# A change to a kernel

A Trainium2 kernel in raw Bass for eight cores. Each change is traced through the code before it is run; then its result is given, and at the end why.

## The inputs

From the reference program:

~~~python
D_MODEL = 1024
BATCH = 8
SEQ = 2048
DEPTH = 1
MEM_LEN = 256
ATT_HEADS = 8
ATT_KV_HEADS = 2
ATT_HEAD_DIM = 64
ATT_WIDTH = ATT_HEADS * ATT_HEAD_DIM
ATT_KV_WIDTH = ATT_KV_HEADS * ATT_HEAD_DIM
WINDOW = 128
ATT_BLOCK = 128
ROPE_THETA = 500000.0
ROPE_DIM = ATT_HEAD_DIM // 4
HG_HEADS = 4
HG_DIM = 128
HG_WIDTH = HG_HEADS * HG_DIM
HG_CHUNK = 64
MIX_WIDTH = ATT_WIDTH + HG_WIDTH
IN_COLS = ATT_WIDTH + 2 * ATT_KV_WIDTH + 4 * HG_WIDTH
X_HEADS = 4
X_HEAD_DIM = D_MODEL // X_HEADS
FFN_HIDDEN = -(-8 * D_MODEL // (3 * 256)) * 256
RMS_EPS = 1e-6
def setup_inputs(seed: int = 0) -> dict:
    key = jax.random.key(seed)
    ks = jax.random.split(key, 20)
    f32 = jnp.float32
    def w(k, shape, fan_in):
        return jax.random.normal(k, shape, f32) * (fan_in ** -0.5)
    def gain(k, shape):
        return 1.0 + 0.02 * jax.random.normal(k, shape, f32)
    x = jax.random.normal(ks[0], (BATCH, SEQ, D_MODEL), f32)
    mem = jax.random.normal(ks[1], (BATCH, MEM_LEN, D_MODEL), f32)
    offset = jax.random.randint(ks[2], (BATCH, 1), 0, 4096, dtype=jnp.int32)
    positions = offset + jnp.arange(SEQ, dtype=jnp.int32)[None, :]
    return {
        'x': x,
        'mem': mem,
        'positions': positions,
        'norm_mix': gain(ks[3], (DEPTH, D_MODEL)),
        'w_in': w(ks[4], (DEPTH, D_MODEL, IN_COLS), D_MODEL),
        'att_sinks': 0.5 * jax.random.normal(ks[5], (DEPTH, ATT_HEADS), f32),
        'att_out_gain': gain(ks[6], (DEPTH, ATT_WIDTH)),
        'hg_lb_logits': 0.5 * jax.random.normal(ks[7], (DEPTH + 1, HG_WIDTH), f32),
        'hg_out_gain': gain(ks[8], (DEPTH, HG_WIDTH)),
        'w_out': w(ks[9], (DEPTH, MIX_WIDTH, D_MODEL), MIX_WIDTH),
        'norm_xattn': gain(ks[10], (DEPTH, D_MODEL)),
        'norm_mem': gain(ks[11], (DEPTH, D_MODEL)),
        'w_xq': w(ks[12], (DEPTH, D_MODEL, D_MODEL), D_MODEL),
        'w_xkv': w(ks[13], (DEPTH, D_MODEL, 2 * D_MODEL), D_MODEL),
        'w_xo': w(ks[14], (DEPTH, D_MODEL, D_MODEL), D_MODEL),
        'norm_ffn': gain(ks[15], (DEPTH, D_MODEL)),
        'w_gate_up': w(ks[16], (DEPTH, D_MODEL, 2 * FFN_HIDDEN), D_MODEL),
        'w_down': w(ks[17], (DEPTH, FFN_HIDDEN, D_MODEL), FFN_HIDDEN),
        'norm_final': gain(ks[18], (D_MODEL,)),
    }
~~~

## The kernel

This version passes the check below. Parts that the changes do not touch are left out, as marked.

~~~python
import numpy as np
import concourse.bass as bass
import concourse.mybir as mybir
from concourse.bass_utils import run_bass_kernel_spmd
F32 = mybir.dt.float32
BF16 = mybir.dt.bfloat16
I32 = mybir.dt.int32
AF = mybir.ActivationFunctionType
ALU = mybir.AluOpType
S = 2048
DM = 1024
G = 512
# ... lines 13 to 51 left out
    def tick(self, key=None):
        self.n += 1
        if key is not None:
            self.log[key] = self.n
        return self.sem, self.step
    def at(self, key):
        return self.sem, self.log.get(key, 0) * self.step
# ... lines 59 to 62 left out
        self.before = None
# ... lines 64 to 67 left out
    def take(self, key, after=None):
        after, self.before = after or self.before, key
        return self._event(("back", after))
    def fill(self, key, tally):
        self.log["full", key] = (tally.name, tally.n)
    def back(self, key, tally):
        self.log["back", key] = (tally.name, tally.n)
    def full(self, key):
        return self._event(("full", key))
# ... lines 77 to 82 left out
O_QKV = 143360
O_HG = 151552
O_HTF = O_HG + 16384
O_TAIL = O_HTF + 32768 + 1536
NSLOT = 22
RING0 = 16
def _alloc(nc):
    M = Mem()
    M.xT = nc.dram_tensor("xT", [DM, S], F32, kind="ExternalInput").ap()
    M.memT = nc.dram_tensor("memT", [DM, MEM], F32, kind="ExternalInput").ap()
    M.pos = nc.dram_tensor("pos", [128, S], I32, kind="ExternalInput").ap()
    M.wu = nc.dram_tensor("wu", [NU, 128, 1024], F32, kind="ExternalInput").ap()
    M.prm = nc.dram_tensor("prm", [128, NPRM], F32, kind="ExternalInput").ap()
    M.cst = nc.dram_tensor("cst", [128, 6 * 128], F32, kind="ExternalInput").ap()
    M.yT = nc.dram_tensor("yT", [DM, S], F32, kind="ExternalOutput").ap()
    M.kvs = nc.dram_tensor("kvs", [128, 16 * MEM], BF16).ap()
    M.yv = M.yT.rearrange("(c p) t -> p c t", p=128)
    M.xv = M.xT.rearrange("(c p) t -> p c t", p=128)
    M.mv = M.memT.rearrange("(c p) t -> p c t", p=128)
    base = (nc.sbuf_base + 63) // 64 * 64
    def at(name, off, shape, dt):
        return nc.alloc_sbuf_tensor_at(name, shape, dt, offset=base + off)
# ... lines 105 to 115 left out
    M.X = [at("X%d" % g, O_X + 16384 * g, [128, 8, G], F32) for g in range(NGRP)]
    M.W = at("W", O_W, [128, NSLOT, 1024], BF16)
    M.H1 = [at("H1%d" % i, O_H1 + 8192 * i, [128, 8, G], BF16) for i in range(2)]
    M.ATT = [at("ATT%d" % i, O_MIX + 4096 * i, [128, 4, G], BF16) for i in range(2)]
    M.REC = [at("REC%d" % i, O_MIX + 8192 + 4096 * i, [128, 4, G], BF16) for i in range(2)]
    M.QA = at("QA", O_QKV, [128, 4, G], BF16)
    M.KA = at("KA", O_QKV + 4096, [128, 2, G], BF16)
    M.VA = at("VA", O_QKV + 6144, [128, 8, 128], BF16)
    new = run(O_X + 3 * 16384, O_W)
    M.COS = new("COS", [128, G], F32)
    M.SIN = new("SIN", [128, G], F32)
    M.T1 = new("T1", [128, G], F32)
    M.T2 = new("T2", [128, G], F32)
    M.PT = [new("PT%d" % i, [128, G], BF16) for i in range(4)]
    M.E = [new("E%d" % i, [128, G], BF16) for i in range(2)]
    M.QC = [new("QC%d" % i, [128, G], BF16) for i in range(2)]
    new = run(O_HG, nc.sbuf_usable_end - base)
    M.TH = [new("TH%d" % i, [128, G], F32) for i in range(2)]
    M.SQ = [new("SQ%d" % i, [128, G], F32) for i in range(2)]
    M.LG = [new("LG%d" % i, [128, G], F32) for i in range(2)]
    M.EN = [new("EN%d" % i, [128, G], F32) for i in range(2)]
    M.RO = [new("RO%d" % i, [128, G], F32) for i in range(2)]
    M.SG = [new("SG%d" % i, [128, G], F32) for i in range(2)]
    M.VR = [new("VR%d" % i, [128, G], BF16) for i in range(2)]
    M.QT = [new("QT%d" % i, [128, G], BF16) for i in range(2)]
    M.KT = [new("KT%d" % i, [128, G], BF16) for i in range(2)]
    M.KD = [new("KD%d" % i, [128, G], BF16) for i in range(2)]
    M.ST = [new("ST%d" % i, [128, 128], F32) for i in range(4)]
    M.SC = [new("SC%d" % i, [128, 128], F32) for i in range(4)]
    M.SGB = [new("SGB%d" % i, [128, 7, 128], BF16) for i in range(2)]
    M.SGC = [new("SGC%d" % i, [128, 128], BF16) for i in range(4)]
    M.AT = [new("AT%d" % i, [128, 2, G], F32) for i in range(2)]
    M.RA = new("RA", [128, 256], F32)
    assert 2 * O_HTF == 2 * O_HG + 32768
    new = run(O_TAIL, nc.sbuf_usable_end - base)
    M.DEN = new("DEN", [128, G], F32)
    M.NQ = [new("NQ%d" % i, [128, G], BF16) for i in range(2)]
    M.NR = new("NR", [128, G], F32)
    M.CB = new("CB", [128, 6, 128], BF16)
    M.PRM = new("PRM", [128, NPRM], F32)
    M.RST = new("RST", [128, G], BF16)
    M.LBT = new("LBT", [128, 20], F32)
    M.ES = new("ES", [128, 4], F32)
    M.EB = new("EB", [128, 4], F32)
    M.AQ = at("AQ", O_HG + 7 * 2048, [128, 2, G], BF16)
    M.MEMX = at("MEMX", O_X, [128, 8, MEM], F32)
    M.KV = at("KV", O_X, [128, 16, MEM], BF16)
    M.MN = at("MN", O_X + 8192, [128, 8, MEM], BF16)
    M.MQ = at("MQ", O_X + 12288, [128, 8, MEM], BF16)
    M.XVT = at("XVT", O_MIX, [128, 8, MEM], BF16)
    M.XW = at("XW", O_QKV, [128, 2, 1024], BF16)
    M.XE = [[at("XE%d%d" % (i, k), O_QKV + 4096 + 2048 * i + 1024 * k, [128, G], BF16) for k in range(2)] for i in range(2)]
    M.XO = [at("XO%d" % i, O_HG + 8192 * i, [128, 8, G], BF16) for i in range(2)]
    M.HTF = [at("HTF%d" % g, O_HTF + 8192 * g, [128, 8, G], BF16) for g in range(NGRP)]
    M.HID = at("HID", O_H1, [128, 8, S], BF16)
# ... lines 171 to 177 stand in the diff
    M.IDENT = M.CB[:, 0, :]
    M.ONES = M.CB[:, 1, :]
    M.PSW = M.CB[:, 2, :]
    M.MCUR = M.CB[:, 3, :]
    M.MPREV = M.CB[:, 4, :]
    M.MBLK = M.CB[:, 5, :]
    return M
KIND = {"f": 0, "q": 1, "v": 2, "g": 3}
NHALF = 8
# ... lines 187 to 195 stand in the diff
    v = [("hv", 2 * hi), ("hv", 2 * hi + 1)]
    if hi == 7:
        xa, wo = [("xa", p) for p in range(8)], [("wout", 2, m) for m in range(4)]
        return [v[0], xa[0], [wo[0], xa[1]], v[1], xa[2], [wo[1], xa[3]], xa[4], [wo[2], xa[5]], xa[6], [wo[3], xa[7]]]
    if hi == 0:
        return [None, None, None, None, v[0], None, None, v[1], None, None]
    if hi == 2:
        kv = [("kv", p) for p in range(8)]
        return [kv[0], v[0], kv[1], kv[2], kv[3], v[1], kv[4], kv[5], kv[6], kv[7]]
    if k == 0:
        return [("wout", g - 2, m) for m in range(8)] + v
    q = [(x, g + 1) for x in QKV]
    return v + q[0:3] + [None] + q[3:7]
def works(hi, s):
    work = slots(hi)[s]
    return work if isinstance(work, list) else [work] if work else []
def ring_units(hi):
    lst = []
    for s in range(10):
        for work in works(hi, s):
            if work[0] == "kv":
                lst += [("kv", 2 * work[1] + k) for k in range(2)]
            elif work[0] == "xa":
                lst += [("xq", work[1] + k) for k in range(2 if work[1] % 2 == 0 else 0)]
            elif work[0] != "hv":
                lst.append(work)
    return lst
def _ring():
    lst = [(x, 0) for x in QKV[0:6]]
    for hi in range(NHALF):
        lst += ring_units(hi)
    return lst + [("wout", 2, m) for m in range(4, 8)] + [("xo", u) for u in range(6)] + [("wout", 3, m) for m in range(8)]
# ... lines 228 to 230 left out
def slot_of(key):
# ... lines 232 to 234 left out
    if key in (("xo", 6), ("xo", 7)):
        return NSLOT + key[1] - 6
    if key == ("q3", 0):
        return slot_of(("hg", "g", 3))
    if key in RINGPOS:
        return RINGPOS[key]
    return (RING0 + key[1]) % NSLOT
def held(s):
    return ("hg", {v: k for k, v in KIND.items()}[s // 2 % 4], 2 * (s // 8) + s % 2)
def unit_of(key):
    kind = key[0]
    if kind == "hg":
        return U_HG + 4 * key[2] + {"f": 0, "q": 1, "g": 2, "v": 3}[key[1]]
    if kind in QKV:
        return {"k": U_KA, "v": U_VA, "qr": U_QR, "q0": U_QA, "q1": U_QA + 1, "q2": U_QA + 2, "q3": U_QA + 3}[kind]
    return {"wout": U_WO, "kv": U_KV, "xq": U_XQ, "xo": U_XO, "ffn": U_FFN}[kind] + key[-1]
class Plan:
    def __init__(self, nc, book):
        self.T = {}
        for name in (
            "none",
            "pe_sum", "pe_proj", "pe_att", "pe_hg",
            "act_sq", "act_r", "act_copy", "act_exp", "act_gate", "act_sin", "act_set",
            "dve_h", "dve_x", "dve_rope", "dve_ang", "dve_mask", "dve_mix", "dve_scan", "dve_state", "dve_copy", "dve_set",
            "dve_gate", "dve_sq", "pool_state", "pool_sq",
        ):
            self.T[name] = Tally(nc, name, book)
        for name in ["in_prm", "in_cst", "in_pos", "in_mem", "out_y", "in_kr", "in_qr0", "in_qr1", "in_qr2", "in_qr3", "out_kv", "in_xk", "in_xv"] + ["in_x0%d" % c for c in range(8)] + ["in_x%s%d" % (s, k) for s in ("1", "0r", "2", "3s", "2r", "3") for k in range(2)]:
            self.T[name] = Tally(nc, name, book, 16)
        for i in range(NSLOT + 2):
            self.T["w%d" % i] = Tally(nc, "w%d" % i, book, 16)
        def bufs(name, n):
            return [Buf("%s%d" % (name, i), book, self.T) for i in range(n)]
        self.ps = bufs("ps", 8)
# ... lines 269 to 275 stand in the diff
        self.vr, self.qt, self.kt, self.kd = bufs("vr", 2), bufs("qt", 2), bufs("kt", 2), bufs("kd", 2)
        self.pt, self.e, self.qc = bufs("pt", 4), bufs("e", 2), bufs("qc", 1)[0]
        self.at, self.ra, self.den = bufs("at", 2), bufs("ra", 1)[0], bufs("den", 1)[0]
        self.att, self.rec = bufs("att", 2), bufs("rec", 2)
        self.qa, self.ka, self.va = bufs("qa", 1)[0], bufs("ka", 2), bufs("va", 2)
# ... lines 281 to 287 stand in the diff
        for b in self.bufs:
            b.before = None
    def dense(self, key):
        self.bank[key] = self.turn
        self.turn = (self.turn + 1) % 3
        return self.bank[key]
def swa_combos(n):
    return [(kt, gg) for kt in ([1] if n == 0 else [0, 1]) for gg in range(2)]
def hg_bank(i):
    return 5 - i % 2
def hg_obank(i):
    return 5 + i % 2
def hg_sbank(i):
    return 3 + 2 * (i % 2)
def _ffn_order(t):
    n = len(THIRDS[t])
    if t == 0:
        return [(0, 0), (0, 1), (0, 2), (1, 0), (1, 1), (1, 2), (0, 3), (1, 3)] + [(jj, g) for jj in range(2, n) for g in range(NGRP)]
    return [(jj, g) for jj in range(n) for g in range(NGRP)]
FIN = [(0, 0, G), (1, 0, G), (2, 0, G), (3, 0, G // 2), (3, G // 2, G // 2)]
FFN_ORDER = [_ffn_order(t) for t in range(3)]
FFN_BASE = [0, 24, 46]
def pe_program(nc, M, P):
    pe, T, PS = nc.tensor, P.T, P.ps
    ONES, IDENT, PSW = M.ONES, M.IDENT, M.PSW
    seen = set()
    def weight(key):
        s = slot_of(key)
        pe.wait_ge(*P.w[s].full(key))
        return M.W[:, s, :] if s < NSLOT else M.XW[:, s - NSLOT, :]
    def done(key, tally="pe_proj"):
        P.w[slot_of(key)].back(key, T[tally])
    def one_sum(tag, g, c, nq):
        b = c % nq
        pe.wait_ge(*P.nq[b].full((tag, g, c)))
        if c == 0:
            pe.wait_ge(*PS[3].take((tag, g)))
        pe.matmul(M.PS[3][:, :], lhsT=ONES, rhs=M.NQ[b][:, :], start=c == 0, stop=c == 7).then_inc(*T["pe_sum"].tick())
        P.nq[b].back((tag, g, c), T["pe_sum"])
        if c == 7:
            PS[3].fill((tag, g), T["pe_sum"])
    def sums(tag, g, nq):
        for c in range(8):
            one_sum(tag, g, c, nq)
    def half_sums(hi, cs):
        if hi in SUMS:
            tag, g = SUMS[hi]
# ... lines 335 to 351 stand in the diff
        pb = P.dense(key)
        for c in range(8):
            if (tag, g) not in seen:
                pe.wait_ge(*T["dve_h"].at((tag, c, g)))
            if c == 0:
                pe.wait_ge(*PS[pb].take(key))
            mm = pe.matmul(M.PS[pb][:, :], lhsT=w[:, c * 128:(c + 1) * 128], rhs=h[:, c, :], start=c == 0, stop=c == 7)
        seen.add((tag, g))
        mm.then_inc(*T["pe_proj"].tick(key))
        PS[pb].fill(key, T["pe_proj"])
    def proj_tokens(wkey, key, g):
        w = weight(wkey)
        pb = P.dense(key)
        h = M.H1[g % 2]
        pe.wait_ge(*PS[pb].take(key))
        for tt in range(4):
            for c in range(8):
                mm = pe.matmul(M.PS[pb][:, tt * 128:(tt + 1) * 128], lhsT=h[:, c, tt * 128:(tt + 1) * 128], rhs=w[:, c * 128:(c + 1) * 128],
                               start=c == 0, stop=c == 7)
        mm.then_inc(*T["pe_proj"].tick(key))
        PS[pb].fill(key, T["pe_proj"])
    def hg(kind, i):
        g, hd = divmod(i, 4)
        wkey = ("hg", kind, hd)
        if kind == "v":
            proj_tokens(wkey, ("h" + kind, i), g)
        else:
            proj(wkey, ("h" + kind, i), "n1", g, M.H1[g % 2])
        if g == NGRP - 1:
            done(wkey)
# ... lines 382 to 407 left out
    def wout(g, m):
        def full(c):
            if m > 0:
                return []
            return [T["dve_mix"].at(("att", c, g))] if c < 4 else [T["dve_mix"].at(("rec", 4 * g + c - 4))]
        proj_add(("wout", g, m), ("wout", g, m), lambda c: M.ATT[g % 2][:, c, :] if c < 4 else M.REC[g % 2][:, c - 4, :], full, 8)
        done(("wout", g, m))
        if m == 7:
            P.att[g % 2].back(g, T["pe_proj"])
            P.rec[g % 2].back(g, T["pe_proj"])
    def mem_sums():
        pe.wait_ge(*T["pool_sq"].at("mem"))
        pe.wait_ge(*PS[3].take(("mem", 0)))
        for c in range(8):
            mm = pe.matmul(M.PS[3][:, 0:MEM], lhsT=ONES, rhs=M.MQ[:, c, :], start=c == 0, stop=c == 7)
        mm.then_inc(*T["pe_sum"].tick())
        PS[3].fill(("mem", 0), T["pe_sum"])
# ... lines 425 to 437 left out
    def xa(p):
# ... lines 439 to 441 left out
        w = [weight(("xq", 2 * h + k)) for k in range(2)]
# ... lines 443 to 453 left out
        if part == 1:
            for k in range(2):
                done(("xq", 2 * h + k))
# ... lines 457 to 459 left out
    def xb(h):
        if h == 0:
            pe.wait_ge(*T["in_xv"].at(0))
        w = [weight(("xo", 2 * h + k)) for k in range(2)]
# ... lines 464 to 471 left out
        for k in range(2):
            done(("xo", 2 * h + k))
    def xo(g, m):
        key = ("xo", g, m)
# ... lines 476 to 480 left out
        for c in range(8):
            if m == 0:
                pe.wait_ge(*T["dve_mix"].at(("xo", g, c)))
# ... lines 484 to 488 left out
        if m == 7:
            P.xo[g % 2].back(g, T["pe_proj"])
# ... lines 491 to 493 left out
    def slot(hi, s):
        for work in works(hi, s):
            if work[0] == "hv":
                hg("v", work[1])
            elif work[0] == "wout":
                wout(*work[1:])
            elif work[0] == "kv":
                kv(work[1])
            elif work[0] == "xa":
# ... lines 503 to 562 left out
    def hg_SS(i):
# ... lines 564 to 566 left out
        pe.matmul(M.PS[sb][:, :], lhsT=ONES, rhs=M.KD[j][:, :], start=True, stop=True).then_inc(*T["pe_hg"].tick())
        PS[sb].fill(("ss", i), T["pe_hg"])
        P.kd[j].back(("o2", i), T["pe_hg"])
    def swa_sc(n, part):
# ... lines 571 to 584 left out
        if part == 1 and j == 0 and g > 0:
            P.ka[(g - 1) % 2].back(g - 1, T["pe_att"])
        if part == 1 and j == 3:
            P.qa.back(g, T["pe_att"])
    def swa_av(n):
        g, j = divmod(n, 4)
        if j == 0:
            pe.wait_ge(*P.va[g % 2].full(g))
# ... lines 593 to 602 left out
        if j == 0 and g > 0:
            P.va[(g - 1) % 2].back(g - 1, T["pe_att"])
        pe.wait_ge(*PS[7].take(("den", n)))
        for idx, (kt, gg) in enumerate(combos):
            mm = pe.matmul(M.PS[7][gg * 64:(gg + 1) * 64, :], lhsT=ONES[:, 0:64], rhs=M.PT[idx][:, :], start=idx // 2 == 0, stop=idx // 2 == last)
# ... lines 608 to 611 left out
    def att_sum(hp):
        pe.wait_ge(*PS[3].take(("att", hp)))
        pe.wait_ge(*P.en[1].full(("aq", hp)))
        for b in range(2):
            for hh in range(4):
                mm = pe.matmul(M.PS[3][:, b * 128:(b + 1) * 128], lhsT=ONES, rhs=M.AQ[:, b, hh * 128:(hh + 1) * 128], start=hh == 0, stop=hh == 3)
        mm.then_inc(*T["pe_att"].tick())
        PS[3].fill(("att", hp), T["pe_att"])
        P.en[1].back(("aq", hp), T["pe_att"])
    def half(hi):
        a, b, c, d = 2 * hi, 2 * hi + 1, 2 * hi - 2, 2 * hi - 1
        n0, n1 = 2 * hi, 2 * hi + 1
# ... lines 624 to 650 left out
        swa_sc(n0, 0)
# ... lines 652 to 655 left out
        swa_sc(n0, 1)
# ... lines 657 to 660 left out
        swa_av(n0)
# ... lines 662 to 673 left out
    def x_scores(n):
# ... lines 675 to 677 left out
        for kt in range(2):
# ... lines 679 to 681 left out
            for c in range(8):
                if ("n2", g) not in seen:
                    pe.wait_ge(*T["dve_h"].at(("n2", c, g)))
# ... lines 685 to 688 left out
            seen.add(("n2", g))
            mm.then_inc(*T["pe_proj"].tick(key))
            PS[pb].fill(key, T["pe_proj"])
        if h == 3:
            P.h1[g % 2].back(("n2", g), T["pe_proj"])
# ... lines 694 to 696 left out
    def x_den(n):
        pe.wait_ge(*P.xt[n % 2].full(n))
        pe.wait_ge(*PS[3].take(("xd", n)))
        pe.matmul(M.PS[3][:, :], lhsT=ONES, rhs=M.XT[n % 2][:, :], start=True, stop=True).then_inc(*T["pe_att"].tick())
        P.xt[n % 2].back(n, T["pe_att"])
        PS[3].fill(("xd", n), T["pe_att"])
    def x_fill(n, k):
        g, h = ITEMS[n]
        if g == 0:
            wout(3, 2 * h + k)
        else:
            xo(g - 1, 2 * h + k)
    pe.wait_ge(*T["in_cst"].at(0))
    sums("n1", 0, 4)
    for x in QKV:
        qkv(x, 0)
        if x == "v":
            swap("k", 0)
        if x == "q0":
            swap("qr", 0)
    for hi in range(NHALF):
        half(hi)
    hg("g", 14)
    hg_T(14)
    wout(2, 4)
    wout(2, 5)
    hg_U(14)
    hg_A(14)
    wout(2, 6)
    hg_T(15)
    wout(2, 7)
    hg_A(15)
    hg("g", 15)
    x_scores(0)
    hg_U(15)
    hg_O(14)
    xb(0)
    hg_O(15)
    xb(1)
    att_sum(7)
    hg_SS(14)
    xb(2)
    hg_SS(15)
    xb(3)
# ... lines 741 to 746 stand in the diff
        if n in XSUMS:
            x_sum(*XSUMS[n])
    for m in range(8):
        xo(3, m)
        if m == 5:
            x_sum("n3", 2)
    def down(t, m, g, nj):
        wkey = ("ffn", FFN_BASE[t] + 2 * nj + m)
        proj_add(wkey, ("hid", t, m, g), lambda c: M.HID[:, c, g * G:(g + 1) * G], lambda c: [T["dve_mix"].at(("hid", t, c, g))] if m == 0 else [], nj)
        if g == NGRP - 1:
            done(wkey)
    def fin_down(p, m):
        g, t0, n = FIN[p]
        wkey, key = ("ffn", FFN_BASE[2] + 2 * len(THIRDS[2]) + m), ("fin", p, m)
        w = weight(wkey)
        pb = P.dense(key)
        for c in range(len(THIRDS[2])):
            if m == 0:
                pe.wait_ge(*T["dve_mix"].at(("hid", 2, c, g)))
            if c == 0:
                pe.wait_ge(*PS[pb].take(key))
            mm = pe.matmul(M.PS[pb][:, 0:n], lhsT=w[:, c * 128:(c + 1) * 128], rhs=M.HID[:, c, g * G + t0:g * G + t0 + n], start=c == 0, stop=c == len(THIRDS[2]) - 1)
        mm.then_inc(*T["pe_proj"].tick(key))
        PS[pb].fill(key, T["pe_proj"])
        if p == len(FIN) - 1:
            done(wkey)
    def fin_sums(p, cs):
        n = FIN[p][2]
        for c in cs:
            pe.wait_ge(*P.fq[c].full((p, c)))
            if c == 0:
                pe.wait_ge(*PS[3].take(("fin", p)))
            pe.matmul(M.PS[3][:, 0:n], lhsT=ONES, rhs=M.FQ[c][:, 0:n], start=c == 0, stop=c == 7).then_inc(*T["pe_sum"].tick())
            P.fq[c].back((p, c), T["pe_sum"])
            if c == 7:
                PS[3].fill(("fin", p), T["pe_sum"])
    pair = 0
    for t, J in enumerate(THIRDS):
        last_jj = [max(i for i, (x, _) in enumerate(FFN_ORDER[t]) if x == jj) for jj in range(len(J))]
        for k, (jj, g) in enumerate(FFN_ORDER[t]):
            for r in range(2):
# ... lines 788 to 790 left out
                for c in range(8):
                    if t == 0 and jj == 0 and r == 0:
                        pe.wait_ge(*T["dve_h"].at(("n3", c, g)))
# ... lines 794 to 801 left out
            if t == 0 and (jj, g) == (0, 2):
                x_sum("n3", 3)
# ... lines 804 to 817 left out
def act_program(nc, M, P):
    act, T, PS = nc.scalar, P.T, P.ps
    def root(key, pb, buf, dst, ncol, inv_n, after=None):
# ... lines 821 to 827 left out
    def square(tag, g, c, nq, src, ready, ncol=G, after=None):
        b = c % nq
        act.wait_ge(*ready)
        act.wait_ge(*P.nq[b].take((tag, g, c), after))
        act.activation(out=M.NQ[b][:, 0:ncol], in_=src, func=AF.Square).then_inc(*T["act_sq"].tick((tag, g, c)))
        P.nq[b].fill((tag, g, c), T["act_sq"])
# ... lines 834 to 837 left out
    def half_squares(hi, cs):
# ... lines 839 to 841 left out
        for c in cs:
            if tag == "n1":
                square(tag, g, c, 2, M.X[min(g, 2)][:, c, :], x_ready(g, c))
            else:
                square(tag, g, c, 2, M.X[g][:, c, :], T["dve_x"].at(("wout", g, c)))
    def copy_out(dst, key, pcols=G, src=None):
# ... lines 848 to 851 left out
    def qc_copy(x, g):
        pb = P.bank[x, g]
        if x in ("q0", "q1", "q2", "q3"):
            if x == "q0":
                act.wait_ge(*P.qa.take(g))
            copy_out(M.QA[:, int(x[1]), :], (x, g))
            return
        if x == "k":
            act.wait_ge(*P.ka[g % 2].take(g, g - 2))
# ... lines 861 to 867 left out
    def va_copy(g):
        act.wait_ge(*P.va[g % 2].take(g, g - 2))
        copy_out(M.VA[:, 4 * (g % 2):4 * (g % 2) + 4, :].rearrange("p a b -> p (a b)"), ("v", g))
        P.va[g % 2].fill(g, T["act_copy"])
# ... lines 872 to 917 left out
    def hg_o2(i):
# ... lines 919 to 921 left out
        act.activation(out=M.KD[j][:, :], in_=M.PS[xb][:, :], func=AF.Square).then_inc(*T["act_sq"].tick(("o2", i)))
        P.kd[j].fill(("o2", i), T["act_sq"])
# ... lines 924 to 942 left out
    def att_sq(hp):
        act.wait_ge(*P.at[hp % 2].full(hp))
        act.wait_ge(*P.en[1].take(("aq", hp)))
        act.activation(out=M.AQ[:, :, :], in_=M.AT[hp % 2][:, :, :], func=AF.Square).then_inc(*T["act_sq"].tick())
        P.en[1].fill(("aq", hp), T["act_sq"])
    def att_root(hp):
        root(("att", hp), 3, P.ra, M.RA, 256, 1.0 / 512)
    def norm_root(tag, g):
        root((tag, g), 3, P.nr, M.NR, MEM if tag == "mem" else G, 1.0 / DM)
    def slot(hi, s):
        for work in works(hi, s):
            if work[0] == "hv":
                hg_v(work[1])
            elif work[0] == "v":
                va_copy(work[1])
            elif work[0] == "kv":
                kv_copy(work[1])
            elif work[0] == "xa":
                xa_copy(work[1])
            elif work[0] != "wout":
                qc_copy(*work)
    def kv_copy(p):
        if p % 2 == 0:
            copy_out(M.KV[:, 2 * p:2 * p + 2, :].rearrange("p a b -> p (a b)"), ("kv", p))
    def xa_copy(p):
        h, b = p // 2, 2 * (p % 2)
        s = ASLOT[2 * b]
        if h == 0:
            for k in range(2):
                act.wait_ge(*P.w[s + k].take("a", held(s + k)))
        pb = P.bank["xa", h, b]
        act.wait_ge(*PS[pb].full(("xa", h, b)))
        act.copy(out=M.W[:, s:s + 2, h * MEM:(h + 1) * MEM], in_=M.PS[pb][:, :].rearrange("p (a b) -> p a b", a=2)).then_inc(*T["act_copy"].tick(("xa", h, b)))
        PS[pb].back(("xa", h, b), T["act_copy"])
    def xb_copy(h):
        for b in (0, 2):
# ... lines 979 to 992 stand in the diff
            act.wait_ge(*PS[pb].full(("xs", n, kt)))
            act.wait_ge(*P.xe[2 * (n % 2) + kt].take(n))
            act.activation(out=M.XE[n % 2][kt][:, :], in_=M.PS[pb][:, :], func=AF.Exp, scale=1.0 / 16).then_inc(*T["act_exp"].tick())
            PS[pb].back(("xs", n, kt), T["act_exp"])
            P.xe[2 * (n % 2) + kt].fill(n, T["act_exp"])
    def half(hi):
        a, b, c, d = 2 * hi, 2 * hi + 1, 2 * hi - 2, 2 * hi - 1
        n0, n1 = 2 * hi, 2 * hi + 1
        half_squares(hi, [0, 1])
        if hi > 0:
            hg_kdt(c)
        hg_tanh(a)
        hg_tanh(b)
        half_squares(hi, [2])
        hg_key(a)
        hg_silu("q", a)
        half_squares(hi, [3])
        if hi > 0:
            hg_kdt(d)
        hg_key(b)
        hg_silu("q", b)
        half_squares(hi, [4, 5])
        if hi > 0:
            hg_silu("g", c)
            half_squares(hi, [6, 7])
            att_sq(hi - 1)
            hg_silu("g", d)
        if hi == 1:
            norm_root(*SUMS[hi])
            hg_o2(c)
# ... lines 1023 to 1032 left out
        if hi in SUMS and hi != 1:
            norm_root(*SUMS[hi])
        slot(hi, 2)
        swa_exp(n0, 0)
        slot(hi, 3)
        hg_exp(a)
        swa_exp(n0, 1)
# ... lines 1040 to 1043 left out
        swa_den(n0)
# ... lines 1045 to 1053 left out
        if hi == 1:
            norm_root("mem", 0)
        swa_den(n1)
        slot(hi, 8)
        slot(hi, 9)
    act.wait_ge(*T["dve_set"].at("lb"))
    act.activation(out=M.LBT[:, 0:4], in_=M.LBT[:, 0:4], func=AF.Tanh, scale=0.5).then_inc(*T["act_set"].tick("lb"))
    act.activation(out=M.ES[:, :], in_=M.PRM[:, 58:62], func=AF.Exp).then_inc(*T["act_set"].tick("es"))
    act.activation(out=M.NR[:, 0:1], in_=M.PRM[:, 0:1], func=AF.Ln, scale=0.0, bias=1.0).then_inc(*T["act_set"].tick())
    for c in range(8):
        square("n1", 0, c, 4, M.X[0][:, c, :], x_ready(0, c))
    norm_root("n1", 0)
    sin_tables(0)
    for x in QKV:
        if x == "v":
            va_copy(0)
        else:
            qc_copy(x, 0)
    act.wait_ge(*T["dve_set"].at("lbt"))
    for hi in range(NHALF):
        half(hi)
    hg_silu("g", 14)
    hg_kdt(14)
    hg_kdt(15)
    att_sq(7)
    hg_silu("g", 15)
    x_exp(0)
    hg_o2(14)
    xb_copy(0)
    hg_o2(15)
    xb_copy(1)
    att_root(7)
    xb_copy(2)
    hg_root(14)
# ... lines 1088 to 1096 stand in the diff
        act.activation(out=M.DEN[:, :], in_=M.PS[3][:, :], func=AF.Ln).then_inc(*T["act_r"].tick(("lnx", n)))
        PS[3].back(("xd", n), T["act_r"])
# ... lines 1099 to 1115 stand in the diff
            pa = 4 + 2 * (pair % 2)
            act.wait_ge(*PS[pa].full((t, jj, g)))
            act.wait_ge(*P.gs[pair % 2].take((t, jj, g)))
            act.activation(out=M.GS[pair % 2][:, :], in_=M.PS[pa][:, :], func=AF.Silu).then_inc(*T["act_gate"].tick())
            PS[pa].back((t, jj, g), T["act_gate"])
            P.gs[pair % 2].fill((t, jj, g), T["act_gate"])
            pair += 1
            if t == 0 and (jj, g) == (0, 2):
                norm_root("n3", 3)
    def fin_squares(p, cs):
        g, t0, n = FIN[p]
        for c in cs:
            act.wait_ge(*T["dve_x"].at(("fin", p, c)))
            act.wait_ge(*P.fq[c].take((p, c)))
            act.activation(out=M.FQ[c][:, 0:n], in_=M.X[g][:, c, t0:t0 + n], func=AF.Square).then_inc(*T["act_sq"].tick())
            P.fq[c].fill((p, c), T["act_sq"])
    def fin_root(p):
        root(("fin", p), 3, P.nr, M.NR, FIN[p][2], 1.0 / DM)
    for p in range(len(FIN)):
        fin_squares(p, range(2))
        if p > 0:
            fin_root(p - 1)
        fin_squares(p, range(2, 8))
    fin_root(len(FIN) - 1)
def dve_program(nc, M, P):
    dve, T, PS = nc.vector, P.T, P.ps
    GCOL = {"n1": 0, "n2": 8, "mem": 16, "n3": 24, "fin": 32}
    def scaled(tag, g, cs, src, dst, ncol=G):
        if cs[0] == 0:
            dve.wait_ge(*P.nr.full((tag, g)))
        for c in cs:
# ... lines 1147 to 1149 left out
        if cs[-1] == 7:
            P.nr.back((tag, g), T["dve_h"])
    ALL = list(range(8))
    def half_norm(hi, cs):
# ... lines 1154 to 1156 left out
        if cs[0] == 0:
            dve.wait_ge(*P.h1[g % 2].take((tag, g)))
        scaled(tag, g, cs, M.X[min(g, 2)], M.H1[g % 2])
    def evict(dst, key, src=None):
# ... lines 1161 to 1179 left out
    def tables(g, step):
# ... lines 1181 to 1184 left out
        elif step == 1:
            dve.wait_ge(*t.at((g, 0)))
            dve.tensor_scalar(out=a, in0=a, scalar1=M.PRM[:, 56:57], scalar2=None, op0=ALU.mult).then_inc(*t.tick((g, 1)))
        elif step == 2:
            dve.wait_ge(*t.at((g, 1)))
            dve.tensor_copy(out=posi, in_=a).then_inc(*t.tick((g, 2)))
        elif step == 3:
            dve.wait_ge(*t.at((g, 2)))
            dve.tensor_copy(out=M.SIN[:, :], in_=posi).then_inc(*t.tick((g, 3)))
        elif step == 4:
            dve.wait_ge(*t.at((g, 3)))
            dve.tensor_tensor(out=M.SIN[:, :], in0=a, in1=M.SIN[:, :], op=ALU.subtract).then_inc(*t.tick((g, 4)))
            dve.tensor_scalar(out=a, in0=a, scalar1=0.25, scalar2=None, op0=ALU.add).then_inc(*t.tick((g, 5)))
        elif step == 5:
            dve.wait_ge(*t.at((g, 5)))
            dve.tensor_copy(out=posi, in_=a).then_inc(*t.tick((g, 6)))
        elif step == 6:
# ... lines 1202 to 1206 left out
    def rope(x, g):
# ... lines 1208 to 1220 left out
        dve.tensor_tensor(out=M.QC[1 if x == "k" else 0][:, :], in0=M.T1[:, :], in1=M.T2[:, :], op=ALU.add).then_inc(*t.tick((x, g)))
    def add_x(key, g, m):
        pb = P.bank[key]
        dve.wait_ge(*PS[pb].full(key))
        dve.tensor_tensor(out=M.X[g][:, m, :], in0=M.PS[pb][:, :], in1=M.X[g][:, m, :], op=ALU.add).then_inc(*T["dve_x"].tick(key))
        PS[pb].back(key, T["dve_x"])
    def wout(g, m):
# ... lines 1228 to 1230 left out
        pb = P.bank["wout", g, m]
        dve.wait_ge(*PS[pb].full(("wout", g, m)))
        dve.tensor_tensor(out=M.X[g][:, m, :], in0=M.PS[pb][:, :], in1=M.X[g][:, m, :], op=ALU.add).then_inc(*T["dve_x"].tick(("wout", g, m)))
        PS[pb].back(("wout", g, m), T["dve_x"])
# ... lines 1235 to 1241 left out
    def hg_rec(i, c0, c1):
        t, j, hd = T["dve_state"], i % 2, i % 4
        for c in range(c0, c1):
# ... lines 1245 to 1253 left out
            elif c >= 4:
                dve.wait_ge(*T["pool_state"].at((i, c - 4)))
            elif c == 0:
                dve.wait_ge(*T["pool_state"].at((i - 1, 6)))
            dve.scalar_tensor_tensor(out=dst[:, :], in0=src[:, :], scalar=decay,
                                     in1=M.PS[6 + c % 2][:, (c // 2) * 128:(c // 2 + 1) * 128], op0=ALU.mult, op1=ALU.add).then_inc(*t.tick((i, c)))
# ... lines 1260 to 1263 left out
    def hg_og(i):
        j, xb, hd = i % 2, hg_obank(i), i % 4
        dve.wait_ge(*T["act_sq"].at(("o2", i)))
        dve.wait_ge(*P.sg[j].full(i))
        dve.scalar_tensor_tensor(out=M.SG[j][:, :], in0=M.PS[xb][:, :], scalar=M.PRM[:, 44 + hd:45 + hd], in1=M.SG[j][:, :],
                                 op0=ALU.mult, op1=ALU.mult).then_inc(*T["dve_mix"].tick(("og", i)))
        PS[xb].back(("o", i), T["dve_mix"])
    def hg_out(i):
        g, hd = divmod(i, 4)
        j, t = i % 2, T["dve_mix"]
        dve.wait_ge(*P.ro[j].full(("ss", i)))
        dve.wait_ge(*t.at(("og", i)))
        if hd == 0:
            dve.wait_ge(*P.rec[g % 2].take(g))
        dve.tensor_tensor(out=M.REC[g % 2][:, hd, :], in0=M.SG[j][:, :], in1=M.RO[j][:, :], op=ALU.mult).then_inc(*t.tick(("rec", i)))
# ... lines 1279 to 1292 left out
    def hg_scan(i):
        j = i % 2
        dve.wait_ge(*T["act_gate"].at(("ln", i)))
        dve.tensor_tensor_scan(out=M.LG[j][:, :], data0=M.RST[:, :], data1=M.LG[j][:, :], initial=0.0, op0=ALU.mult,
                               op1=ALU.add).then_inc(*T["dve_scan"].tick(("b", i)))
# ... lines 1298 to 1307 left out
    def swa_att(n):
# ... lines 1309 to 1312 left out
        dve.tensor_tensor(out=M.AT[hp % 2][:, b, :], in0=M.PS[6][:, :], in1=M.DEN[:, :], op=ALU.mult).then_inc(*T["dve_mix"].tick(("at", n)))
        PS[6].back(("so", n), T["dve_mix"])
        P.den.back(n, T["dve_mix"])
        P.at[hp % 2].fill(hp, T["dve_mix"])
    def att_scale(hp, hh):
        g, k = divmod(hp, 2)
        if hh == 0:
            dve.wait_ge(*P.ra.full(("att", hp)))
            if k == 0:
                dve.wait_ge(*P.att[g % 2].take(g))
        dve.scalar_tensor_tensor(out=M.ATT[g % 2][:, hh, 256 * k:256 * (k + 1)].rearrange("p (a b) -> p a b", a=2),
                                 in0=M.AT[hp % 2][:, :, hh * 128:(hh + 1) * 128], scalar=M.PRM[:, 40 + hh:41 + hh],
                                 in1=M.RA[:, :].rearrange("p (a b) -> p a b", a=2), op0=ALU.mult, op1=ALU.mult).then_inc(*T["dve_mix"].tick(("att", hh, g)))
        if hh == 3:
            P.at[hp % 2].back(hp, T["dve_mix"])
            P.ra.back(("att", hp), T["dve_mix"])
    def slot(hi, s):
        for work in works(hi, s):
            if work[0] == "wout":
                wout(*work[1:])
            elif work[0] == "kv":
                kv_copy(work[1])
            elif work[0] == "xa":
# ... lines 1336 to 1340 left out
    def half(hi):
        a, b, c, d = 2 * hi, 2 * hi + 1, 2 * hi - 2, 2 * hi - 1
        n0, n1 = 2 * hi, 2 * hi + 1
        if hi > 0:
# ... lines 1345 to 1354 left out
            if hi == 1:
                half_norm(hi, ALL[0:4])
            hg_og(c)
            if hi == 1:
                half_norm(hi, ALL[4:8])
# ... lines 1360 to 1366 left out
        swa_mask(n0, 0)
        slot(hi, 3)
        slot_rope(hi, 2)
        swa_mask(n0, 1)
        hg_gate(a)
        slot(hi, 4)
        if hi != 1:
            half_norm(hi, ALL[0:2])
# ... lines 1375 to 1378 left out
        if hi != 1:
            half_norm(hi, ALL[2:4])
        swa_att(n0)
        swa_mask(n1, 1)
        slot(hi, 6)
        if hi != 1:
            half_norm(hi, ALL[4:6])
# ... lines 1386 to 1390 left out
        if hi != 1:
            half_norm(hi, ALL[6:8])
# ... lines 1393 to 1395 left out
        if hi == 1:
            scaled("mem", 0, ALL, M.MEMX, M.MN, MEM)
# ... lines 1398 to 1402 left out
    dve.memset(M.RST[:, :], 1.0).then_inc(*T["dve_set"].tick("one"))
    dve.wait_ge(*T["dve_set"].at("one"))
    dve.memset(M.RST[:, :].rearrange("p (c s) -> p c s", s=64)[:, :, 0], 0.0).then_inc(*T["dve_set"].tick("rst"))
    dve.wait_ge(*T["act_set"].at("lb"))
    for k, (s1, s2) in enumerate([(0.25, -0.25), (-0.25, 0.25)]):
        dve.tensor_scalar(out=M.LBT[:, 4 * k + 4:4 * k + 8], in0=M.LBT[:, 0:4], scalar1=s1, scalar2=s2, op0=ALU.mult, op1=ALU.add).then_inc(*T["dve_set"].tick("lbt"))
# ... lines 1409 to 1412 left out
    for c in ALL:
        dve.wait_ge(*T["in_x0%d" % c].at(0))
    scaled("n1", 0, ALL, M.X[0], M.H1[0])
# ... lines 1416 to 1421 left out
    wout(2, 4)
    wout(2, 5)
    hg_am(14)
    hg_rec(14, 0, 8)
    wout(2, 6)
    wout(2, 7)
# ... lines 1428 to 1432 left out
    xb_copy(0)
    hg_og(15)
    xb_copy(1)
    for hh in range(4):
        att_scale(7, hh)
    xb_copy(2)
    hg_out(14)
    xb_copy(3)
    hg_out(15)
    def x_fill(n, k):
        g, h = ITEMS[n]
        if g == 0:
            wout(3, 2 * h + k)
        else:
            add_x(("xo", g - 1, 2 * h + k), g - 1, 2 * h + k)
    def x_mul(n):
        g, h = ITEMS[n]
        dve.wait_ge(*P.den.full(("xd", n)))
        if h == 0:
            if n == 0:
                dve.wait_ge(*T["dve_mix"].at(("rec", 15)))
            dve.wait_ge(*P.xo[g % 2].take(g))
        for kt in range(2):
            dve.wait_ge(*P.xe[2 * (n % 2) + kt].full(n))
            dve.tensor_tensor(out=M.XO[g % 2][:, 2 * h + kt, :], in0=M.XE[n % 2][kt][:, :], in1=M.DEN[:, :], op=ALU.mult).then_inc(*T["dve_mix"].tick(("xo", g, 2 * h + kt)))
            P.xe[2 * (n % 2) + kt].back(n, T["dve_mix"])
        P.den.back(("xd", n), T["dve_mix"])
    def x_add(n):
        for kt in range(2):
            dve.wait_ge(*P.xe[2 * (n % 2) + kt].full(n))
# ... lines 1463 to 1512 stand in the diff
            pa = 4 + 2 * (pair % 2)
            dve.wait_ge(*PS[pa + 1].full((t, jj, g)))
            dve.wait_ge(*P.gs[pair % 2].full((t, jj, g)))
            if k == 0:
                dve.wait_ge(*T["pe_proj"].at(("xs", NIT - 1, 1) if t == 0 else ("hid", t - 1, 7, 3)))
            dve.tensor_tensor(out=M.HID[:, jj, g * G:(g + 1) * G], in0=M.PS[pa + 1][:, :], in1=M.GS[pair % 2][:, :],
                              op=ALU.mult).then_inc(*T["dve_mix"].tick(("hid", t, jj, g)))
            PS[pa + 1].back((t, jj, g), T["dve_mix"])
# ... lines 1521 to 1527 stand in the diff
            for m in range(8):
                for g in range(NGRP):
                    add_x(("hid", t, m, g), g, m)
    def fin_add(p, m):
        g, t0, n = FIN[p]
        key = ("fin", p, m)
        pb = P.bank[key]
        dve.wait_ge(*PS[pb].full(key))
        x = M.X[g][:, m, t0:t0 + n]
        dve.tensor_tensor(out=x, in0=M.PS[pb][:, 0:n], in1=x, op=ALU.add).then_inc(*T["dve_x"].tick(key))
        PS[pb].back(key, T["dve_x"])
    def fin_scaled(p, cs):
        g, t0, n = FIN[p]
        if cs[0] == 0:
            dve.wait_ge(*P.nr.full(("fin", p)))
        for c in cs:
            x = M.X[g][:, c, t0:t0 + n]
            dve.scalar_tensor_tensor(out=x, in0=x, scalar=M.PRM[:, GCOL["fin"] + c:GCOL["fin"] + c + 1], in1=M.NR[:, 0:n],
                                     op0=ALU.mult, op1=ALU.mult).then_inc(*T["dve_h"].tick(("fin", c, p)))
        if cs[-1] == 7:
            P.nr.back(("fin", p), T["dve_h"])
    for p in range(len(FIN)):
        for m in range(8):
            fin_add(p, m)
            if p >= 1 and m >= 4:
                fin_scaled(p - 1, ALL[2 * m - 8:2 * m - 6])
    fin_scaled(len(FIN) - 1, ALL)
def pool_program(nc, M, P):
    pool, T = nc.gpsimd, P.T
    def load(key, after=None):
# ... lines 1558 to 1560 left out
        dst = M.W[:, s, 0:n] if s < NSLOT else M.XW[:, s - NSLOT, 0:n]
# ... lines 1562 to 1586 left out
        for key in lst[0:6]:
# ... lines 1588 to 1591 left out
        for key in lst[6:8]:
# ... lines 1593 to 1598 left out
        for key in lst[8:]:
# ... lines 1600 to 1609 left out
    for m in range(4, 8):
        load(("wout", 2, m))
    for u in range(2):
        load(("xo", u))
    pool.wait_ge(*P.qa.take("xw", 3))
    for u in (6, 7):
        load(("xo", u))
    hg_states(14)
    for u in range(2, 6):
        load(("xo", u))
    hg_states(15)
    for m in range(8):
        load(("wout", 3, m))
    for v in range(6):
        load(("ffn", v))
    for v in range(6, len(FFN_UNITS)):
        s = slot_of(("ffn", v))
        load(("ffn", v), None if v >= NSLOT else "a" if s in ASLOT else "b")
def sp_program(nc, M, P):
    sp, T = nc.sync, P.T
    def x_load(name, g, src, k):
        sp.dma_start(out=M.X[g][:, 4 * k:4 * k + 4, :], in_=M.xv[:, 4 * k:4 * k + 4, src * G:(src + 1) * G]).then_inc(*T["in_x%s%d" % (name, k)].tick(0))
# ... lines 1632 to 1641 left out
    for c in range(8):
        sp.dma_start(out=M.X[0][:, c, :], in_=M.xT[c * 128:(c + 1) * 128, 0:G]).then_inc(*T["in_x0%d" % c].tick(0))
# ... lines 1644 to 1677 left out
    sp.wait_ge(*P.att[0].take("xv", 2))
    sp.dma_start(out=M.XVT[:, :, :].rearrange("p a b -> p (a b)"), in_=M.kvs[:, 2048:4096]).then_inc(*T["in_xv"].tick(0))
    for p, (g, t0, nt) in enumerate(FIN):
        n = 4 if nt == G else 2
        for k in range(0, 8, n):
            sp.wait_ge(*T["dve_h"].at(("fin", k + n - 1, p)))
            sp.dma_start(out=M.yv[:, k:k + n, g * G + t0:g * G + t0 + nt], in_=M.X[g][:, k:k + n, t0:t0 + nt]).then_inc(*T["out_y"].tick("all"))
# ... lines 1685 to 1687 left out
    M = _alloc(nc)
    P = Plan(nc, book)
# ... lines 1690 to 1702 left out
def _build_units(inp):
# ... lines 1704 to 1738 left out
    for i, (kind, t, idx) in enumerate(FFN_UNITS):
# ... lines 1740 to 1742 left out
        elif kind == "up":
# ... lines 1744 to 1813 left out
~~~

## The check

Each version is built for the chip and then run in the instruction-level simulator with its race detector on. The run must end, and the outputs must be finite and agree with the reference within bounds. A version can fail by a data race, a semaphore race, a deadlock, NaN or inf, wrong values, a read of memory that it has not written, or a refusal by the build. The simulator fills memory that was never written with NaN and refuses most reads of bytes that still belong to an earlier tile.

## Change 1, to the kernel above

~~~diff
--- before.py
+++ after.py
@@ -171,7 +171,7 @@
     M.GS = [at("GS%d" % i, O_QKV + 4096 + 2048 * i, [128, G], F32) for i in range(2)]
     M.NQ += [at("NQ%d" % (2 + i), O_TAIL - 2048 + 1024 * i, [128, G], BF16) for i in range(2)]
     M.XT = [at("XT%d" % i, O_TAIL - 2048 + 1024 * i, [128, G], BF16) for i in range(2)]
-    M.XQ = at("XQ", O_QKV, [128, 4, G], BF16)
+    M.XQ = [at("XQ0", O_QKV, [128, 4, G], BF16), at("XQ1", O_HTF + 3 * 8192, [128, 4, G], BF16)]
     M.FQ = [at("FQ%d" % c, O_HTF + 1024 * c, [128, G], BF16) for c in range(8)]
     M.PS = [nc.alloc_psum_tensor("PS%d" % i, [128, G], F32) for i in range(8)]
     M.PST = M.PS[4][:, :].bitcast(BF16)
@@ -187,9 +187,9 @@
 ITEMS = [(g, h) for g in range(NGRP) for h in range(4)]
 NIT = len(ITEMS)
 SUMS = {1: ("n1", 1), 2: ("n1", 2), 4: ("n1", 3), 7: ("n2", 0)}
-XSUMS = {1: ("n2", 1), 4: ("n2", 2), 7: ("n2", 3), 10: ("n3", 0), 14: ("n3", 1)}
-XNORM = {2: ("n2", 1), 5: ("n2", 2), 8: ("n2", 3), 11: ("n3", 0), 15: ("n3", 1)}
-XSQ = {n0 + q: (tag, g, q) for tag, g, n0 in (("n2", 1, 0), ("n2", 2, 2), ("n2", 3, 5), ("n3", 0, 8), ("n3", 1, 12)) for q in range(2)}
+XSUMS = {4: ("n2", 2), 7: ("n2", 3), 10: ("n3", 0), 14: ("n3", 1)}
+XNORM = {5: ("n2", 2), 8: ("n2", 3), 11: ("n3", 0), 15: ("n3", 1)}
+XSQ = {0: ("n2", 1), 3: ("n2", 2), 6: ("n2", 3), 9: ("n3", 0), 13: ("n3", 1)}
 QKV = ["k", "v", "qr", "q0", "q1", "q2", "q3"]
 def slots(hi):
     g, k = divmod(hi, 2)
@@ -269,7 +269,7 @@
         self.w = bufs("w", NSLOT + 2)
         self.h1 = bufs("h1", 2)
         self.nq = bufs("nq", 4)
-        self.xq, self.xt = bufs("xq", 1)[0], bufs("xt", 2)
+        self.xq, self.xt = bufs("xq", 2), bufs("xt", 2)
         self.nr = bufs("nr", 1)[0]
         self.th, self.sq, self.lg, self.en = bufs("th", 2), bufs("sq", 2), bufs("lg", 2), bufs("en", 2)
         self.ro, self.sg, self.fq = bufs("ro", 2), bufs("sg", 2), bufs("fq", 8)
@@ -281,7 +281,7 @@
         self.xe, self.xo, self.gs = bufs("xe", 4), bufs("xo", 2), bufs("gs", 2)
         self.bufs = (self.ps + self.w + self.h1 + self.nq + [self.nr] + self.th + self.sq + self.lg + self.en + self.ro + self.sg + self.fq
                      + self.vr + self.qt + self.kt + self.kd + self.pt + self.e + [self.qc] + self.at + [self.ra, self.den]
-                     + self.att + self.rec + [self.qa] + self.ka + self.va + self.xe + self.xo + self.gs + [self.xq] + self.xt)
+                     + self.att + self.rec + [self.qa] + self.ka + self.va + self.xe + self.xo + self.gs + self.xq + self.xt)
         self.bank = {}
         self.turn = 0
     def restart(self):
@@ -335,17 +335,10 @@
             for c in cs:
                 one_sum(tag, g, c, 2)
     def x_sum(tag, g):
-        early = (tag, g) == ("n2", 1)
         pe.wait_ge(*P.nq[0].full((tag, g, "x")))
         pe.wait_ge(*PS[3].take((tag, g)))
-        pe.matmul(M.PS[3][:, :], lhsT=ONES, rhs=M.NQ[0][:, :], start=True, stop=not early).then_inc(*T["pe_sum"].tick())
+        pe.matmul(M.PS[3][:, :], lhsT=ONES, rhs=M.NQ[0][:, :], start=True, stop=True).then_inc(*T["pe_sum"].tick())
         P.nq[0].back((tag, g, "x"), T["pe_sum"])
-        for c in range(4 if early else 0):
-            if c % 2 == 0:
-                pe.wait_ge(*T["act_sq"].at((tag, g, 1, c // 2)))
-            pe.matmul(M.PS[3][:, :], lhsT=ONES, rhs=M.XQ[:, c, :], start=False, stop=c == 3).then_inc(*T["pe_sum"].tick())
-        if early:
-            P.xq.back((tag, g, 1), T["pe_sum"])
         PS[3].fill((tag, g), T["pe_sum"])
     def proj(wkey, key, tag, g, h):
         w = weight(wkey)
@@ -741,6 +734,8 @@
     for n in range(NIT):
         if n + 1 < NIT:
             x_scores(n + 1)
+        if n == 1:
+            x_sum("n2", 1)
         x_fill(n, 0)
         x_den(n)
         x_fill(n, 1)
@@ -979,14 +974,13 @@
             s = BSLOT[2 * h + b // 2]
             act.wait_ge(*P.w[s].take("b", "xk" if h == 0 else held(s)))
             copy_out(M.W[:, s, 0:512], ("xb", h, b))
-    def x_square(tag, g, q, k):
-        c = 4 * q + 2 * k
-        act.wait_ge(*T["dve_x"].at(("wout" if tag == "n2" else "xo", g, c + 1)))
-        if k == 0:
-            act.wait_ge(*P.xq.take((tag, g, q)))
-        act.activation(out=M.XQ[:, 2 * k:2 * k + 2, :], in_=M.X[g][:, c:c + 2, :], func=AF.Square).then_inc(*T["act_sq"].tick((tag, g, q, k)))
-        if k == 1:
-            P.xq.fill((tag, g, q), T["act_sq"])
+    def x_square(tag, g, q):
+        for c in range(4 * q, 4 * q + 4, 2):
+            act.wait_ge(*T["dve_x"].at(("wout" if tag == "n2" else "xo", g, c + 1)))
+            if c == 4 * q:
+                act.wait_ge(*P.xq[q].take((tag, g)))
+            act.activation(out=M.XQ[q][:, c % 4:c % 4 + 2, :], in_=M.X[g][:, c:c + 2, :], func=AF.Square).then_inc(*T["act_sq"].tick())
+        P.xq[q].fill((tag, g), T["act_sq"])
     def x_exp(n):
         for kt in range(2):
             pb = P.bank["xs", n, kt]
@@ -1088,9 +1082,14 @@
     xb_copy(3)
     hg_root(15)
     for n in range(NIT):
+        if n == 0:
+            for q in range(2):
+                x_square(*XSQ[n], q)
         if n + 1 < NIT:
             x_exp(n + 1)
-        if n in XSQ:
+        if n == 1:
+            norm_root("n2", 1)
+        if n in XSQ and n > 0:
             x_square(*XSQ[n], 0)
         act.wait_ge(*PS[3].full(("xd", n)))
         act.wait_ge(*P.den.take(("xd", n)))
@@ -1099,17 +1098,15 @@
         act.wait_ge(*T["act_r"].at(("lnx", n)))
         act.activation(out=M.DEN[:, :], in_=M.DEN[:, :], func=AF.Exp, scale=-1.0).then_inc(*T["act_r"].tick())
         P.den.fill(("xd", n), T["act_r"])
-        if n in XSQ:
+        if n in XSQ and n > 0:
             x_square(*XSQ[n], 1)
         if n in XSUMS:
             norm_root(*XSUMS[n])
     for q in range(2):
-        for k in range(2):
-            x_square("n3", 2, q, k)
+        x_square("n3", 2, q)
     norm_root("n3", 2)
     for q in range(2):
-        for k in range(2):
-            x_square("n3", 3, q, k)
+        x_square("n3", 3, q)
     pair = 0
     for t, J in enumerate(THIRDS):
         for jj, g in FFN_ORDER[t]:
@@ -1463,50 +1460,55 @@
         dve.wait_ge(*P.xt[n % 2].take(n))
         dve.tensor_tensor(out=M.XT[n % 2][:, :], in0=M.XE[n % 2][0][:, :], in1=M.XE[n % 2][1][:, :], op=ALU.add).then_inc(*T["dve_sq"].tick())
         P.xt[n % 2].fill(n, T["dve_sq"])
-    def x_four(tag, g, q):
-        t, key = T["dve_sq"], (tag, g, q)
-        if (tag, g, q) == ("n2", 1, 1):
-            return
-        dve.wait_ge(*P.xq.full(key))
-        dve.tensor_tensor(out=M.XQ[:, 0:2, :], in0=M.XQ[:, 0:2, :], in1=M.XQ[:, 2:4, :], op=ALU.add).then_inc(*t.tick((key, "two")))
-        dve.wait_ge(*t.at((key, "two")))
-        if q == 0:
-            dve.wait_ge(*P.nq[0].take((tag, g, "x"), ("n2", 0, 6) if (tag, g) == ("n2", 1) else None))
-        elif (tag, g) == ("n2", 2):
-            dve.wait_ge(*P.nq[1].take((tag, g, "x"), ("n2", 0, 7)))
-        dve.tensor_tensor(out=M.NQ[q][:, :], in0=M.XQ[:, 0, :], in1=M.XQ[:, 1, :], op=ALU.add).then_inc(*t.tick((key, "one")))
-        P.xq.back(key, t)
-        if q == 1:
-            dve.wait_ge(*t.at((key, "one")))
-            dve.tensor_tensor(out=M.NQ[0][:, :], in0=M.NQ[0][:, :], in1=M.NQ[1][:, :], op=ALU.add).then_inc(*t.tick())
+    def x_tree(tag, g):
+        t, key = T["dve_sq"], (tag, g)
+        for q in range(2):
+            dve.wait_ge(*P.xq[q].full(key))
+        dve.tensor_tensor(out=M.XQ[0][:, :, :], in0=M.XQ[0][:, :, :], in1=M.XQ[1][:, :, :], op=ALU.add).then_inc(*t.tick((key, 4)))
+        P.xq[1].back(key, t)
+        dve.wait_ge(*t.at((key, 4)))
+        dve.tensor_tensor(out=M.XQ[0][:, 0:2, :], in0=M.XQ[0][:, 0:2, :], in1=M.XQ[0][:, 2:4, :], op=ALU.add).then_inc(*t.tick((key, 2)))
+        dve.wait_ge(*t.at((key, 2)))
+        dve.wait_ge(*P.nq[0].take((tag, g, "x"), ("n2", 0, 6) if key == ("n2", 1) else None))
+        dve.tensor_tensor(out=M.NQ[0][:, :], in0=M.XQ[0][:, 0, :], in1=M.XQ[0][:, 1, :], op=ALU.add).then_inc(*t.tick())
+        P.xq[0].back(key, t)
         P.nq[0].fill((tag, g, "x"), t)
     def x_norm(n, cs):
         if n not in XNORM:
             return
-        tag, g = XNORM[n]
+        norm_chunks(*XNORM[n], cs)
+    def norm_chunks(tag, g, cs):
         dst = M.H1[g % 2] if tag == "n2" else M.HTF[g]
         if cs[0] == 0 and tag == "n2":
             dve.wait_ge(*P.h1[g % 2].take(("n2", g)))
         scaled(tag, g, cs, M.X[g], dst)
     for n in range(NIT):
         x_add(n)
+        if n == 2:
+            norm_chunks("n2", 1, ALL[2:4])
         x_norm(n, ALL[0:2])
         x_fill(n, 0)
+        if n == 0:
+            x_tree(*XSQ[n])
+        if n == 2:
+            norm_chunks("n2", 1, ALL[4:6])
         x_norm(n, ALL[2:4])
         x_mul(n)
+        if n == 2:
+            norm_chunks("n2", 1, ALL[6:8])
         x_norm(n, ALL[4:6])
         x_fill(n, 1)
+        if n == 1:
+            norm_chunks("n2", 1, ALL[0:2])
         x_norm(n, ALL[6:8])
-        if n in XSQ:
-            x_four(*XSQ[n])
+        if n in XSQ and n > 0:
+            x_tree(*XSQ[n])
     for m in range(8):
         add_x(("xo", 3, m), 3, m)
-        if m in (1, 3):
-            x_four("n3", 2, m // 2)
+        if m == 2:
+            x_tree("n3", 2)
         if m >= 6:
             scaled("n3", 2, ALL[4 * (m - 6):4 * (m - 5)], M.X[2], M.HTF[2])
-        if m == 6:
-            x_four("n3", 3, 0)
     pair = 0
     for t, J in enumerate(THIRDS):
         for k, (jj, g) in enumerate(FFN_ORDER[t]):
@@ -1521,7 +1523,7 @@
             P.gs[pair % 2].back((t, jj, g), T["dve_mix"])
             pair += 1
             if t == 0 and k == 0:
-                x_four("n3", 3, 1)
+                x_tree("n3", 3)
             if t == 0 and 2 <= k <= 5:
                 scaled("n3", 3, ALL[2 * (k - 2):2 * (k - 1)], M.X[3], M.HTF[3])
         if t < 2:
~~~

### Trace

1. The hunks in order.
- `_alloc`: `XQ` becomes two tiles, `XQ0` at `O_QKV` and `XQ1` at `O_HTF + 3 * 8192`, 4096 B per partition each.
- Schedules: ("n2",1) leaves `XSUMS` and `XNORM`; `XSQ` holds one entry per sum, at n = 0, 3, 6, 9, 13.
- Plan: `xq` becomes two Bufs, and `self.bufs` follows.
- PE `x_sum`: one matmul into PS[3]; the early branch goes. A call is added at n == 1.
- ACT `x_square`: one call per q, two activations, tally `act_sq`. At n == 0 both calls stand before `x_exp(1)`. `norm_root("n2", 1)` comes at n == 1.
- DVE: `x_four` becomes `x_tree`; `norm_chunks` for ("n2",1) is spread over n = 1 and 2; the tail calls move.

2. Who else uses the bytes of `XQ1`? From `O_HG`, with the printed shapes laid end to end: six float pairs take 24576, four bf16 pairs 8192 (32768), ST and SC 4096 (36864), SGB 3584 (40448), SGC 1024 (41472), AT 8192 (49664), RA 1024 (50688). `O_TAIL` is 16384 + 32768 + 1536 = 50688, which agrees. XQ1 covers 40960 to 45056: SGC2, SGC3 and most of AT0.

3. Is AT0 dead when ACT first writes XQ1? AT0 last holds hp = 6. Its ACT reader, `att_sq(6)`, is in half 7. Its DVE reader ends with `P.ra.back(("att", hp), T["dve_mix"])` at hh == 3. `att_root(7)` reuses `P.ra` through `root`, whose body is left out; the Buf pattern puts a take of ra there, which is the wait on that back. `att_root(7)` precedes the n loop, so AT0 is very probably covered.

4. SGC2 and SGC3: their uses are in left-out lines. If PE reads them in `hg_O(14)` and `hg_O(15)`, then `hg_o2(15)` on ACT reads the bank that `hg_O(15)` fills, and ACT runs it before the loop. This gives no finding from printed lines.

5. XQ1 against HTF[3]: `scaled("n3", 3, ...)` writes HTF[3] from k == 2, after `nr.full(("n3", 3))`. That comes from `norm_root`, from `x_sum("n3", 3)`, from the fill by `x_tree("n3", 3)`, whose last add waits for the adds that read XQ1. Closed.

6. XQ0 lies at `O_QKV`, and so does `M.XW = at("XW", O_QKV, [128, 2, 1024], BF16)`: the same 4096 bytes. XW holds ("xo",6) and ("xo",7), since `slot_of` returns `NSLOT + key[1] - 6`. They are read by `xb(3)`, through `weight(("xo", 2 * h + k))` with h = 3. What orders that read before the first write of XQ0?

7. The first write is now at n == 0, before `x_exp(1)`: `x_square("n2", 1, 0)`. Its waits:
- `T["dve_x"].at(("wout", "g=1", c+1))`, in effect wout(1,1) and wout(1,3). `slots` puts wout(1, m) in half 6, so these say nothing of `xb(3)`.
- `P.xq[0].take(("n2", 1))`. It is the first take; `after or self.before` is None and nothing has backed that key. It gives no wait on PE's use of XW, which is recorded on `P.w[22]` and `P.w[23]` by `done`.

8. Do ACT's earlier waits cover `xb(3)`? ACT's last steps are `xb_copy(3)` and `hg_root(15)`. The copy runs `for b in (0, 2):`, with `s = BSLOT[2 * h + b // 2]` and destination `M.W[:, s, 0:512]`. So b // 2 picks the memory tile and b even is the first 512 columns; the odd banks belong to DVE's own `xb_copy(3)`. ACT thus waits for banks 0 and 2 of `xb(3)`, never for 3. `hg_root(15)` needs `hg_SS(15)`, which PE issues before `xb(3)`:

`hg_SS(15)` then `xb(3)`.

It adds nothing.

9. Bank 3 of `xb(3)` needs both weights (the contraction over k = 0, 1), columns 512 to 1023: XW bytes 1024 to 2047 and 3072 to 4095. `XQ[0][:, 0:2, :]` covers 0 to 2047 and `XQ[0][:, 2:4, :]` covers 2048 to 4095, so both activations hit bytes that bank 3 reads. The loop body of `xb` is left out; with the banks issued 0, 1, 2, 3, bank 3 follows the last thing ACT has waited for. The Trainium skill's architecture page says that engines run in parallel and are ordered only by semaphores, so ACT's write has no order against this PE read.

10. Was this closed before? The old loop ran `x_exp(n + 1)` first. `x_exp(1)` waits `PS[pb].full(("xs", 1, kt))`, whose matmuls PE issues after `xb(3)`. The skill's TensorE page says that MATMULs start and complete in program order, so that wait covered the whole of `xb(3)`. The hunk puts `x_square` ahead of it, and the cover goes with the move.

11. Could DVE supply it? DVE waits for bank 3 in `xb_copy(3)`, but ACT waits on no later DVE event before the write: `hg_root(15)` takes a `ro` Buf used by an item of long before, and the `dve_x` ticks are from half 6. Nothing printed closes it.

12. Deadlock? `x_tree("n2", 1)` on DVE at n = 0 needs only ACT's squares, which ACT issues before `x_exp(1)`. PE at n == 1: `x_scores(2)`, `x_sum`, then `x_den(1)`; ACT: `x_exp(2)`, `norm_root`, then the wait on ("xd",1). The PS[3] order agrees. DVE finishes H1[1] chunks 6 and 7 at n = 2, and `x_scores(4)` needs them at n = 3. No cycle.

13. Other reuse. XQ0 and XQ1 at n = 3: DVE backs both in `x_tree` at n = 0, and `take` follows that back. For ("n3",2), ACT waits on the tree of n = 13. PE's `x_sum("n3", 2)` follows `xo(3, 5)`, while DVE's tree follows the add of (3,2). `x_tree` writes `NQ[0]` after ("n2",0,6) is released. Operands are bf16 in SBUF on ACT and DVE, which is legal. The value is the full sum of eight squares, 4+4, then 2, then 1.

14. Weighing: the arithmetic, turns and reuse of XQ1 hold up as far as the printed lines show. The one fault is the first write of `XQ[0]` over XW while bank 3 of `xb(3)` may still be reading it. A race detector that goes by ordering should report it on any schedule, even where the timing happens to be kind. The remaining doubt is the left-out body of `xb`. The forecast is a data race between ACT's `x_square("n2", 1, 0)` and PE's `xb(3)`.

Verdict before the run: it fails with a data race (chance of passing: 14 in 100).

### Result

The version failed with a data race.

~~~text
RaceCondition: Single-core race (core 0)
WRITE(XQ0_140) without proper synchronization with prior op READ(XW_122) which is PE instruction #2413, but this WRITE is only synchronized with PE instructions through #2412.
Prior Instruction I-3530 :  PE Matmult out=[dt.float32@PS0_set:[[512, 128], [1, 512]]] in=[dt.bfloat16@XW_122_set+512:[[2048, 128], [1, 512]], dt.bfloat16@XVT_121_set+1664:[[2048, 128], [1, 128]]] start_tensor_calc=True stop_tensor_calc=False tile_size=(128, 128) tile_position=(0, 0) 
Current Instruction I-8480 : ACT Activation out=[dt.bfloat16@XQ0_140_set:[[2048, 128], [1, 1024]]] in=[dt.float32@X1_44_set:[[4096, 128], [1, 1024]], 0, 1, 0] func=ActivationFunctionType.Square  update:S[act_sq]++1
~~~

## Trying a fix

Steps 6 to 10 found it. PE #2413 reads XW_122 from column 512: the opening bank 3 matmul of `xb(3)`, into PS0. ACT's XQ0_140 write is ordered only through #2412. Waiting on ("xo", 7), backed by `done` after `xb(3)`, supplies the order and keeps the squares early.

~~~diff
--- before.py
+++ after.py
@@ -1084,4 +1084,5 @@
     for n in range(NIT):
         if n == 0:
+            act.wait_ge(*P.w[slot_of(("xo", 7))].take("xq", ("xo", 7)))
             for q in range(2):
                 x_square(*XSQ[n], q)
~~~

`done(("xo", 2 * h + k))` likely records the count of bank 3's last matmul, so the wait covers all PE reads of XW and, by PE order, `hg_O(14)` and `hg_O(15)` before them, which guards XQ1's bytes too. ACT issues its own `xb_copy(3)` first, so no cycle appears. What remains is a race the first one hid, over AT0 or SGC in left-out lines; a pass is likely. Chance of passing: 86 in 100.

The patched version passed the check.

The pass confirms that the one wait cures the race, and that no second one shows; the patched version was not run on a chip. "which guards XQ1's bytes too" is not shown by PE order alone: that speaks for PE's own reads, while AT0 is read by `att_sq` on ACT and `att_scale` on DVE, and whether the wait also carries PE's earlier waits on those was not traced. What the wait records, and PE's use of SGC, were guesses at left-out lines. ACT's early squares no longer overlap bank 3.

## Why change 1 failed

An overlay needs an order between the old tile's last uses, here PE's reads, and the new tile's first writer. A first `P.xq[0].take` gives none. In the passing kernel the wait of `x_exp(1)` did, since its matmuls follow `xb(3)` and complete in program order. A chip could be harmed: the Trainium skill's architecture page says engines run in parallel, synchronized only by semaphores, so squares could replace weights before PE reads them.

The trace in hindsight. The forecast was right. Steps 7 to 10 decided it. Step 12 is false in "needs only ACT's squares": `x_tree("n2", 1)` also waits for `P.nq[0].take(..., ("n2", 0, 6))`, which step 13 names; the absence of a cycle still stands. Step 13 is false in "Operands are bf16 in SBUF on ACT": ACT's squares read `M.X`, which is F32; only their output is bf16, and nothing in the verdict turns on it.

Steps 3, 4, 8, 9 and 11 rested partly on left-out bodies (`root`, the users of SGC, `xb`, `hg_root`). The first result settles step 8, step 9's place for bank 3 after the last PE work that ACT has waited for, and step 11's finding that nothing closes the gap. The patched version passed with no separate wait for `XQ1`, so its bytes are ordered there. Whether that order comes from what steps 3 and 4 name or partly from the new wait, no run shows.

To carry over. When an operation that writes an overlaid buffer is moved ahead of another on its own engine, check which of the overtaken operation's waits ordered the old readers and writers of those bytes. A fresh Buf's first `take` with no `after` gives no such order.
